# A change to a kernel

A Trainium2 kernel in raw Bass. Each change is traced through the code before it is run; then its result is given, and at the end why.

## The inputs

From the reference program:

~~~python
D_MODEL = 1024
BATCH = 1
SEQ = 1024
DEPTH = 1
MIX_W = D_MODEL
M_HEADS = 4
M_HEAD_DIM = MIX_W // (2 * M_HEADS)
M_W = M_HEADS * M_HEAD_DIM
M_CHUNK = 128
CONV_K = 5
N_GATE = 4 * M_HEADS
A_HEADS = 4
A_V_DIM = (MIX_W - M_W) // A_HEADS
A_NOPE = A_V_DIM
A_ROPE = A_NOPE // 2
A_W = A_HEADS * A_V_DIM
Q_LORA = 3 * D_MODEL // 8
KV_LORA = D_MODEL // 4
ROPE_BASE = 10000.0
Q_BLOCK = 128
N_GROUPS = 4
EXP_PER_GROUP = 8
N_EXPERTS = N_GROUPS * EXP_PER_GROUP
TOP_K = 2
D_EXPERT = D_MODEL // 2
MOE_BLOCK = 128
POS_OFFSET_MAX = 1024
LN_EPS = 1e-5
RMS_EPS = 1e-6
IN_SIZES = (M_W, M_W, M_W, M_W, N_GATE, Q_LORA, KV_LORA, A_ROPE)
N_IN = 4 * M_W + N_GATE + Q_LORA + KV_LORA + A_ROPE
kernel_name = 'hymba_mlstm_mla_hmoe_deepnorm_encoder'
_drawn_inputs = setup_inputs
def setup_inputs(seed: int = 0) -> dict:
    key = jax.random.key(seed)
    ks = iter(jax.random.split(key, 48))
    f32 = jnp.float32
    L, D = DEPTH, D_MODEL
    beta = (8.0 * DEPTH) ** -0.25
    def nrm(shape, scale):
        return scale * jax.random.normal(next(ks), shape, f32)
    x = nrm((BATCH, SEQ, D), 1.0)
    c = nrm((BATCH, D), 1.0)
    positions = (jnp.arange(SEQ, dtype=jnp.int32)[None, :]
                 + jax.random.randint(next(ks), (BATCH, 1), 0, POS_OFFSET_MAX, dtype=jnp.int32))
    fb = jnp.linspace(3.0, 6.0, M_HEADS, dtype=f32)
    zb = jnp.zeros((M_HEADS,), f32)
    gate_base = jnp.stack([zb, fb, zb, fb])
    return {
        'x': x,
        'c': c,
        'positions': positions,
        'w_ada': nrm((L, D, 6 * D), 0.5 * D ** -0.5),
        'b_ada': nrm((L, 6 * D), 0.02),
        'w_in': nrm((L, D, N_IN), D ** -0.5),
        'conv_w': nrm((L, CONV_K, 2 * M_W), CONV_K ** -0.5),
        'conv_b': nrm((L, 2 * M_W), 0.02),
        'gate_b': gate_base[None] + nrm((L, 4, M_HEADS), 0.1),
        'mh_norm_g': 1.0 + nrm((L, M_W), 0.02),
        'q_norm_g': 1.0 + nrm((L, Q_LORA), 0.02),
        'kv_norm_g': 1.0 + nrm((L, KV_LORA), 0.02),
        'w_uq': nrm((L, Q_LORA, A_HEADS * (A_NOPE + A_ROPE)), Q_LORA ** -0.5),
        'w_ukv': nrm((L, KV_LORA, A_HEADS * (A_NOPE + A_V_DIM)), KV_LORA ** -0.5),
        'attn_norm_g': 1.0 + nrm((L, A_W), 0.02),
        'w_out': nrm((L, MIX_W, D), beta * MIX_W ** -0.5),
        'ln1_g': 1.0 + nrm((L, D), 0.02),
        'ln1_b': nrm((L, D), 0.02),
        'w_rg': nrm((L, D, N_GROUPS), D ** -0.5),
        'b_rg': nrm((L, N_GROUPS), 0.01),
        'w_re': nrm((L, D, N_EXPERTS), D ** -0.5),
        'b_re': nrm((L, N_EXPERTS), 0.01),
        'w_gate': nrm((L, N_EXPERTS, D, D_EXPERT), D ** -0.5),
        'w_up': nrm((L, N_EXPERTS, D, D_EXPERT), D ** -0.5),
        'w_down': nrm((L, N_EXPERTS, D_EXPERT, D), beta * D_EXPERT ** -0.5),
        'ln2_g': 1.0 + nrm((L, D), 0.02),
        'ln2_b': nrm((L, D), 0.02),
    }
def setup_inputs(seed=0):
    import zlib
    import numpy as np
    out = dict(_drawn_inputs(seed))
    spreads = {}
    factors = {'conv_b': 8.0,
     'mh_norm_g': 22.0,
     'q_norm_g': 8.0,
     'kv_norm_g': 4.097,
     'attn_norm_g': 14.253,
     'b_rg': 8.0,
     'b_re': 5.828,
     'ln2_g': 7.73,
     'ln2_b': 7.83}
    for name, (base, spread) in spreads.items():
        noise = np.random.default_rng([zlib.crc32(name.encode()), seed]).standard_normal(out[name].shape)
        drawn = base * np.exp(spread * noise) if base else spread * noise
        out[name] = jnp.asarray(drawn.astype(out[name].dtype))
    for name, factor in factors.items():
        out[name] = (out[name] * factor).astype(out[name].dtype)
    return out
~~~

## The kernel

This version passes the check below. Parts that the changes do not touch are left out, as marked.

~~~python
from contextlib import ExitStack, contextmanager
import numpy as np
import concourse.bass as bass
from concourse import mybir
F32 = mybir.dt.float32
I32 = mybir.dt.int32
ALU = mybir.AluOpType
ACT = mybir.ActivationFunctionType
AX = mybir.AxisListType.X
P = 128
D = 1024
T = 1024
TT = T // P
KD = D // P
H = 4
HD = 128
QL, KVL, RO = 384, 256, 64
NTOK = 1744
E, EG, NG = 32, 8, 4
FE = 512
# ... lines 21 to 27 left out
EARLY = 2 * D // 512
# ... lines 29 to 35 left out
PC = 256
C_ID, C_UFW, C_UBW, C_E127, C_E0, C_ONE, C_MFW, C_MBW, C_US = (i * P for i in range(9))
C_SUM = 9 * P
# ... lines 39 to 66 left out
        self.eng, self.sem, self.n, self.off = eng, sem, 0, 0
    def link(self, ins):
        ins.then_inc(self.sem, 1)
        self.n += 1
        self.eng.wait_ge(self.sem, self.off + self.n if self.n else self.off)
# ... lines 72 to 87 left out
class Kernel:
    def __init__(self, nc, ins, out):
        self.nc, self.i, self.out = nc, ins, out
        self.ctx = ExitStack()
        self.live = []
        self.scratch_dram()
    def sb(self, name, shape, dt=F32, ctx=None):
        return (ctx or self.ctx).enter_context(self.nc.sbuf_tensor(name, shape, dt))
    def sem(self, name):
        self.live.append(self.nc.alloc_semaphore(name=name))
        return self.live[-1]
    def clear_semaphores(self):
        self.nc.clear_and_free_semaphores(self.live)
        self.nc.all_engine_barrier()
        self.live = []
    def scratch_dram(self):
        d = lambda n, s, dt=F32: self.nc.dram_tensor(n, s, dt, kind="Internal").ap()
        self.u2d = d("u2_rows", (T, D))
        self.x1d = d("x1_rows", (T, D))
        self.ybuf = d("expert_rows", (2 * T, D))
        self.md = d("m_rows_by_head", (2, H, T))
        self.ad, self.bd = d("a_rows_by_head", (2 * H * T,)), d("log_f_sums", (2 * TT * H,))
    def build(self):
        nc = self.nc
        with self.ctx:
            self.ps = self.ctx.enter_context(nc.psum_tensor("ps", [P, 8, 512], F32))
            self.cst = self.sb("cst", [P, C_END])
            self.gate2 = self.sb("gate2", [P, D])
            self.lg = self.sb("logits", [P, TT, NG + E])
            self.br = self.sb("b_router", [P, NG + E])
            with ExitStack() as mix:
# ... lines 119 to 124 stand in the diff
                by_tile = lambda at, n: self.lat_in[:, TT * at:TT * (at + n)].rearrange("p (t n) -> p t n", t=TT)
                self.cq, self.ckv, self.kr = by_tile(0, QL), by_tile(QL, KVL), by_tile(QL + KVL, RO)
                self.gt = self.sb("gates", [P, TT, 16], ctx=mix)
                self.uT = self.sb("uT", [P, KD, T], ctx=mix)
                with ExitStack() as up:
                    self.vaug = self.sb("vaug", [P, TT, H, HD + 1], ctx=up)
                    with ExitStack() as first:
                        self.ca = self.sb("c_act", [P, KD], ctx=up)
                        self.wt = self.sb("w_in_tok", [P, KD, NTOK], ctx=first)
                        self.s_wqk = [self.sem(f"w_qk_loaded{j}") for j in range(2)]
                        self.w_qk = self.mod[:, 2:4, :].rearrange("p j (k n) -> p j k n", k=KD)
                        self.project_tokens()
                    self.qkT = self.sb("qkT", [P, 8, T], ctx=up)
                    self.project_channels(up)
                    self.mlstm(up)
                self.clear_semaphores()
                self.s_wo = self.sem("w_out_loaded")
                self.wo = self.uT[:]
                self.oa = self.lat_in[:, 0:TT * H * HD].rearrange("p (t n) -> p t n", t=TT)
                self.attention()
                self.output_projection()
            self.clear_semaphores()
# ... lines 147 to 151 left out
    def project_tokens(self):
        nc, ps, cst, mod = self.nc, self.ps, self.cst, self.mod
        s_const, s_c, s_cact, s_brow = self.sem("const_loaded"), self.sem("c_loaded"), self.sem("c_activated"), self.sem("b_ada_loaded")
        s_w = [self.sem(f"w_ada_loaded{n}") for n in range(EARLY)]
        s_mm, s_part, s_col, s_bcol, s_mod = (self.sem(n) for n in ("mod_partial", "mod_partial_copied", "mod_columns", "b_ada_turned", "mod_ready"))
# ... lines 157 to 162 left out
        s_v, s_one = self.sem("proj_dve"), self.sem("ones_col")
# ... lines 164 to 171 left out
        with ExitStack() as x, nc.Block() as block:
            cc = self.sb("c_cols", [P, KD], ctx=x)
            brow = self.sb("b_ada_rows", [32, P], ctx=x)
            part = mod[:, 4, :].rearrange("p (j n) -> p j n", j=2)
# ... lines 176 to 185 left out
            def _(sp):
                sp.dma_start(cc[:], self.i["c"].rearrange("(p k) -> p k", k=KD)).then_inc(s_c, 16)
                sp.dma_start(xs[:, 0], x_t[0]).then_inc(s_x[0], 16)
                for n in range(EARLY):
                    sp.dma_start(w[n], w_ada[:, :, n * 512:n * 512 + 512]).then_inc(s_w[n], 16)
# ... lines 191 to 201 left out
            def _(pool):
                nc.gpsimd.memset(self.vaug[:, :, :, HD:HD + 1], 1.0).then_inc(s_one, 1)
            @block.vector
            def _(dve):
# ... lines 206 to 226 left out
                def values(t):
                    dve.wait_ge(s_g[0], t + 1)
                    nc.vector.tensor_copy(self.vaug[:, t, :, 0:HD], ps[:, 2, :].rearrange("p (h d) -> p h d", h=H)).then_inc(s_e[0], 1)
# ... lines 230 to 250 left out
            def _(act):
# ... lines 252 to 254 left out
                nc.scalar.activation(ca[:], cc[:], ACT.Silu).then_inc(s_cact, 1)
                def partial(n):
                    act.wait_ge(s_mm, n + 1)
                    if n > 1:
                        act.wait_ge(s_col, n - 1)
                    nc.scalar.copy(part[:, n % 2], ps[:, 2 + n % 2, :]).then_inc(s_part, 1)
                def std(t):
                    act.wait_ge(s_var, t + 1)
                    nc.scalar.activation(ve[:, 1:2], ve[:, 0:1], ACT.Sqrt).then_inc(s_std, 1)
# ... lines 264 to 272 left out
                def latents(t):
                    act.wait_ge(s_g[3], t + 1)
                    nc.scalar.copy(self.ckv[:, t, :], ps[:, 5, 0:256])
                    nc.scalar.copy(self.kr[:, t, :], ps[:, 5, 256:320]).then_inc(s_e[3], 1)
# ... lines 277 to 289 left out
            def _(pe):
                def partial(n):
                    if n > 1:
                        pe.wait_ge(s_part, n - 1)
                    pe.wait_ge(s_w[n], 16)
                    for k in range(KD):
                        j = 32 * (k % 4)
                        mm = nc.tensor.matmul(ps[j:j + 32, 2 + n % 2, :], ca[:, k:k + 1].to_broadcast([P, 32]), w[n][:, k, :],
                                              start=k < 4, stop=k >= 4)
                    mm.then_inc(s_mm, 1)
                def columns(n):
                    pe.wait_ge(s_part, n + 1)
                    for c in range(4):
                        o = ps[:, 6, n * 4 + c:n * 4 + c + 1]
                        mm = nc.tensor.matmul(o, part[:, n % 2, c * P:(c + 1) * P], self.c(C_SUM, 1), start=True, stop=True)
                    mm.then_inc(s_col, 1)
                def turn(t):
# ... lines 307 to 310 left out
                    for k in range(KD):
                        mm = nc.tensor.transpose(ps[:, k // 4, (k % 4) * P:(k % 4 + 1) * P], xn[:, t % 2, k * P:(k + 1) * P], ident)
                    mm.then_inc(s_tr, 1)
                def products(t, groups):
# ... lines 315 to 317 left out
                    for g in groups:
# ... lines 319 to 323 left out
                        for k in range(KD):
                            mm = nc.tensor.matmul(ps[:, 2 + g, 0:n], self.uT[:, k, t * P:(t + 1) * P], wt[:, k, c0:c0 + n],
                                                  start=k == 0, stop=k == KD - 1)
                        mm.then_inc(s_g[g], 1)
# ... lines 328 to 345 left out
    def project_channels(self, up):
        nc, ps = self.nc, self.ps
        s_w = self.s_wqk
        s_mm = [self.sem(f"qk_product{j}") for j in range(2)]
        s_raw = [self.sem(f"qk_raw{j}") for j in range(2)]
        s_cv = [self.sem(f"qk_conv{j}") for j in range(2)]
        s_act = [self.sem(f"qk_silu{j}") for j in range(2)]
        s_cw, s_v, s_pad = self.sem("conv_w_loaded"), self.sem("conv_dve"), self.sem("conv_pad")
        s_pos, s_sq, s_ms, s_std, s_tr, s_sin = (self.sem(n) for n in ("pos_loaded", "lat_squared", "lat_var", "lat_std", "angles_reduced", "sines"))
        s_gb, s_nf, s_e, s_l, s_lf, s_b, s_a = (self.sem(n) for n in (
            "gate_b_loaded", "neg_abs_f", "exp_f", "ln_f", "log_f_ready", "b_product", "a_by_head"))
        s_at, s_atc, s_ast, s_rows, s_M, s_mst, s_mt = (self.sem(n) for n in (
            "a_turned", "a_rows_copied", "a_rows_stored", "a_rows_loaded", "M_rows_ready", "M_rows_stored", "M_tile_loaded"))
# ... lines 359 to 364 stand in the diff
        self.wg = self.sb("wg", [P, 2, TT, H], ctx=up)
        self.dec = self.sb("decay", [P, 2, TT, H], ctx=up)
        self.emm = self.sb("exp_neg_m", [P, 2, TT, H], ctx=up)
        self.mb0 = self.sb("m_spread", [P, 2, H, P], ctx=up)
        self.s_mb = [[self.sem(f"ml_m_spread{d}{j}") for j in range(2)] for d in range(2)]
        self.s_lw = [self.sem(f"w_ada_late_loaded{j}") for j in range(2)]
        self.w_late0 = self.mod[:, 0:2, :].rearrange("p a (k n) -> p (a k) n", n=PC)
        w_ada = self.i["w_ada"].rearrange("(p k) n -> p k n", k=KD)
        with ExitStack() as x, nc.Block() as block:
            w = self.w_qk
            raw = self.sb("qk_raw", [P, 2, T + 4], ctx=x)
            acc = self.sb("qk_acc", [P, 2, T], ctx=x)
            cw = self.sb("conv_w", [P, 8, 6], ctx=x)
# ... lines 378 to 389 left out
            mcol = self.sb("m_col", [P, 2, 2, TT, H], ctx=x)
            mend = self.sb("m_end", [P, 2, 2, TT, H], ctx=x)
            mg = self.gate2[:, 0:H * HD]
            flat = lambda a: a.rearrange("p d c h -> p (d c h)")
            gt5 = self.gt[:].rearrange("p c (d y h) -> p y d c h", d=2, y=2)
            qkf = self.qkT[:].rearrange("p k t -> p (k t)")
            sq = qkf[:, 0:TT * QL].rearrange("p (t n) -> p t n", t=TT)
# ... lines 397 to 403 left out
            def _(sp):
# ... lines 405 to 407 left out
                with nc.allow_non_contiguous_dma("small convolution weights"):
                    for tap in range(5):
                        sp.dma_start(cw[:, :, tap], self.i["conv_w"][tap].rearrange("(c p) -> p c", p=P)).then_inc(s_cw, 16)
                    sp.dma_start(cw[:, :, 5], self.i["conv_b"].rearrange("(c p) -> p c", p=P)).then_inc(s_cw, 16)
                sp.dma_start(mg, self.i["mh_norm_g"].partition_broadcast(P)).then_inc(s_mg, 16)
                def weights(c):
                    sp.wait_ge(s_mm[c % 2], c // 2)
                    sp.dma_start(w[:, c % 2], w_q[:, :, c * P:(c + 1) * P]).then_inc(s_w[c % 2], 16)
# ... lines 416 to 436 left out
                for d in range(2):
                    at = d * (TT - 1) * P
                    sp.dma_start(self.mb0[:, d], self.md[d][:, at:at + P].partition_broadcast(P)).then_inc(self.s_mb[d][0], 16)
                sp.dma_start(self.w_late0, w_ada[:, :, EARLY * 512:EARLY * 512 + PC]).then_inc(self.s_lw[0], 16)
            @block.gpsimd
            def _(pool):
                nc.gpsimd.memset(step[:], 0.0).then_inc(s_zero, 1)
                pool.wait_ge(s_mg, 16)
                nc.gpsimd.tensor_tensor(self.hm[:], self.hm[:], mg.unsqueeze(1).to_broadcast([P, TT, H * HD]), ALU.mult).then_inc(s_gm, 1)
                pool.wait_ge(s_gm, 1)
            @block.tensor
            def _(pe):
                m_ = nc.tensor
                def products(c):
                    j = c % 2
                    pe.wait_ge(s_w[j], 16 * (c // 2 + 1))
                    if c > 1:
                        pe.wait_ge(s_raw[j], c // 2)
                    for half in range(2):
# ... lines 456 to 462 stand in the diff
                    mm = m_.matmul(ps[:, 4, d * 32:d * 32 + 32], self.c(u), lf[:, d].rearrange("p c h -> p (c h)"), start=True, stop=True)
                mm.then_inc(s_b, 1)
                products(1)
                pe.wait_ge(s_a, 1)
                m_.matmul(ps[0:64, 5, P:P + 1], flat(lf[:]), self.c(C_ONE, 1), start=True, stop=True)
                m_.transpose(ps[0:64, 5, 0:P], ahc[:].rearrange("p d h c -> p (d h c)"), self.c(C_ID)).then_inc(s_at, 1)
# ... lines 469 to 471 left out
                m_.transpose(ps[:, 6, 0:64], mT[:], self.cst[0:64, C_ID:C_ID + 64]).then_inc(s_mc, 1)
                products(6)
                pe.wait_ge(s_mb, 1)
                for d, e in enumerate((C_E127, C_E0)):
                    mm = m_.matmul(ps[:, 7, d * 64:d * 64 + 64], self.c(e), mcol[:, :, d].rearrange("p q c h -> p q (c h)"), start=True, stop=True)
                mm.then_inc(s_mb2, 1)
                products(7)
            @block.scalar
            def _(act):
                a = nc.scalar
                a.activation(sq, self.cq[:], ACT.Square).then_inc(s_sq, 1)
                a.activation(sq2, self.ckv[:], ACT.Square).then_inc(s_sq, 1)
                act.wait_ge(s_nf, 1)
                a.activation(flat(nf[:]), flat(nf[:]), ACT.Exp).then_inc(s_e, 1)
                act.wait_ge(s_e, 1)
                a.activation(flat(nf[:]), flat(nf[:]), ACT.Ln, bias=1.0).then_inc(s_l, 1)
                act.wait_ge(s_ms, 1)
                a.activation(self.rlat[:], self.rlat[:], ACT.Sqrt).then_inc(s_std, 1)
# ... lines 490 to 509 stand in the diff
                v = nc.vector
                v.memset(raw[:, :, 0:2], 0.0).then_inc(s_pad, 1)
                v.memset(raw[:, :, T + 2:T + 4], 0.0).then_inc(s_pad, 1)
# ... lines 513 to 518 left out
                v.scalar_tensor_tensor(out=flat(nf[:]), in0=f, scalar=-1.0, in1=f, op0=ALU.mult, op1=ALU.min).then_inc(s_nf, 1)
# ... lines 520 to 533 left out
                v.scalar_tensor_tensor(out=flat(lf[:]), in0=f, scalar=0.0, in1=flat(nf[:]), op0=ALU.min, op1=ALU.subtract).then_inc(s_lf, 1)
# ... lines 535 to 538 left out
                v.tensor_scalar(self.rlat[:, 1], self.rlat[:, 1], 1.0 / KVL, RMS_EPS, ALU.mult, ALU.add).then_inc(s_ms, 1)
# ... lines 540 to 550 left out
                def convolved(c):
                    j = c % 2
                    dve.wait_ge(s_raw[j], c // 2 + 1)
                    if c > 1:
                        dve.wait_ge(s_act[j], c // 2)
                    ch.link(v.tensor_scalar(acc[:, j], raw[:, j, 0:T], cw[:, c, 0:1], cw[:, c, 5:6], ALU.mult, ALU.add))
                    for tap in range(1, 5):
                        op = v.scalar_tensor_tensor(out=acc[:, j], in0=raw[:, j, tap:tap + T], scalar=cw[:, c, tap:tap + 1],
                                                    in1=acc[:, j], op0=ALU.mult, op1=ALU.add)
                        if tap < 4:
# ... lines 561 to 566 stand in the diff
                    ch.link(v.tensor_tensor(flat(self.acol[:]), flat(g2[:, 0]), flat(bcol[:]), ALU.subtract))
                    v.tensor_copy(ahc[:], self.acol[:].rearrange("p d c h -> p d h c")).then_inc(s_a, 1)
                def turned():
# ... lines 570 to 577 left out
                def m_columns():
                    dve.wait_ge(s_mc, 1)
                    ch.link(v.tensor_copy(mcol[:, 1], ps[:, 6, 0:64].rearrange("p (d h c) -> p d c h", d=2, h=H)))
                    v.tensor_tensor(flat(mcol[:, 0]), flat(mcol[:, 1]), flat(bcol[:]), ALU.add).then_inc(s_mb, 1)
                def factors():
# ... lines 583 to 592 left out
                    op.then_inc(s_f, 1)
# ... lines 594 to 596 left out
                convolved(1)
                turned()
                convolved(2)
                convolved(3)
                maxima()
                convolved(4)
                convolved(5)
# ... lines 604 to 610 stand in the diff
        S = {n: [self.sem(f"ml_{n}{d}") for d in range(2)] for n in N}
        s_mb = self.s_mb
        s_v, s_c0 = self.sem("ml_dve"), self.sem("ml_state0")
        s_lw = self.s_lw
        s_lb = [self.sem(f"b_ada_late_loaded{r}") for r in range(4)]
# ... lines 616 to 621 stand in the diff
            mb = [self.mb0, mb1]
            cst8 = sb("Caug", [P, 2, H, HD + 1])
            den = sb("den", [P, 2, H])
            hn = HD + 1
            w_late = [self.w_late0, sb("w_ada_late", [P, KD, PC])[:]]
            part = sb("late_partial", [P, PC])
            late_rows = [self.mod[:, 2, :], self.mod[:, 3, :], self.mod[:, 4, :], self.gate2[:]]
            late = lambda n: late_rows[n // 4][:, n % 4 * PC:(n % 4 + 1) * PC]
            HALVES = [(i, d) for i in range(TT) for d in range(2)]
# ... lines 631 to 633 left out
            def _(sp):
                def modulation(n):
                    if n > 1:
                        sp.wait_ge(s_lp, n - 1)
                    at = EARLY * 512 + n * PC
                    sp.dma_start(w_late[n % 2], w_ada[:, :, at:at + PC]).then_inc(s_lw[n % 2], 16)
                def maxima(i, d):
                    if i > 1:
                        sp.wait_ge(S["mm"][d], i - 1)
                        sp.wait_ge(S["a"][d], i - 1)
                    sp.dma_start(mb[i % 2][:, d], self.md[d][:, cols(i, d)].partition_broadcast(P)).then_inc(s_mb[d][i % 2], 16)
# ... lines 645 to 651 left out
                maxima(*HALVES[4])
                maxima(*HALVES[5])
                for k in range(len(HALVES) - 2):
                    modulation(k + 2)
                    if k + 6 < len(HALVES):
# ... lines 657 to 662 stand in the diff
                def decays(i, d):
                    c = chunk(i, d)
                    act.wait_ge(s_mb[d][i % 2], 16 * (i // 2 + 1))
                    if i > 0:
                        act.wait_ge(S["q"][d], i)
                    for h in range(H):
                        op = a.activation(ab[:, d, h, :], mb[i % 2][:, d, h, :], ACT.Exp, bias=self.mext[:, d, c + 1, h:h + 1], scale=-1.0)
                    op.then_inc(S["a"][d], 1)
                    act.wait_ge(S["mm"][d], i + 1)
# ... lines 672 to 688 left out
                for k in range(len(HALVES)):
                    if k + 3 < len(HALVES):
                        decays(*HALVES[k + 3])
                    act.wait_ge(s_lp, k + 1)
                    if k > 0:
                        act.wait_ge(s_ls, k)
                    a.copy(part[:], ps[:, 7, 0:PC]).then_inc(s_lpc, 1)
# ... lines 696 to 698 left out
            def _(pe):
# ... lines 700 to 743 left out
                def partial(n):
# ... lines 745 to 750 left out
                    m.then_inc(s_lp, 1)
                def spread(n):
                    pe.wait_ge(s_lpc, n + 1)
                    t.matmul(ps[:, 7, PC:2 * PC], self.c(C_SUM), part[:], start=True, stop=True).then_inc(s_ls, 1)
# ... lines 755 to 770 left out
            def _(dve):
# ... lines 772 to 774 left out
                def masked(i, d):
                    dve.wait_ge(s_mb[d][i % 2], 16 * (i // 2 + 1))
                    if i > 0:
                        dve.wait_ge(S["p"][d], i)
                    v.tensor_tensor(w[:, d], mb[i % 2][:, d], self.c((C_MFW, C_MBW)[d]).unsqueeze(1).to_broadcast([P, H, P]), ALU.add).then_inc(S["mm"][d], 1)
# ... lines 780 to 789 left out
                def rows(i, d):
# ... lines 791 to 797 left out
                    v.tensor_tensor(self.hdir[:, d, c:c + 1, :].rearrange("p a (b h e) -> p (a b) h e", b=2, h=2),
                                    po[:, :, :, 0:HD], den4.to_broadcast([P, 2, 2, HD]), ALU.mult).then_inc(S["h"][d], 1)
# ... lines 800 to 822 left out
                for k, (i, d) in enumerate(HALVES):
# ... lines 824 to 829 left out
                    if k + 2 < len(HALVES):
                        weighted(*HALVES[k + 2])
                modulated(len(HALVES) - 1)
    def attention(self):
        with ExitStack() as at:
            self.latent_projections(at)
# ... lines 836 to 842 stand in the diff
        self.qnT = self.sb("qnT", [P, TT + 1, H, P], ctx=at)
        self.qrT = self.sb("qrT", [P, TT + 1, 2, P], ctx=at)
        self.knT = self.sb("knT", [P, H, T], ctx=at)
        self.krT = self.sb("krT", [P, T], ctx=at)
        self.va = self.sb("va", [P, TT, H * HD], ctx=at)
        s_cen, s_sq, s_var, s_std = (self.sem(n) for n in ("mln_centred", "mln_squared", "mln_var", "mln_std"))
# ... lines 849 to 861 stand in the diff
            tmp = self.sb("qr_tmp", [P, H, 32], ctx=x)
# ... lines 863 to 872 stand in the diff
                nc.gpsimd.memset(self.qrT[:, TT:TT + 1], 0.0)
            @block.vector
            def _(dve):
                v = nc.vector
                ch = Chain(dve, s_v)
                for s in (s_kne, s_qrot):
                    dve.sem_inc(s, 1)
                def norm(t):
# ... lines 881 to 883 left out
                    v.tensor_tensor(tn[:, QL:QL + KVL].unsqueeze(1), self.ckv[:, bass.ds(t, 1), :],
                                    self.rlat[:, 1, bass.ds(t, 1)].unsqueeze(2).to_broadcast([P, 1, KVL]), ALU.mult).then_inc(s_n, 1)
                def rotate(t):
                    dve.wait_ge(s_kn, t + 1)
                    v.tensor_copy(self.knT[:, :, bass.ds(t * P, P)], ps[:, 3, :].rearrange("p (h t) -> p h t", h=H)).then_inc(s_kne, 1)
                    dve.wait_ge(s_qr, t + 1)
# ... lines 890 to 899 left out
                    v.tensor_tensor(qr[:, :, 32:64], qr[:, :, 32:64], tmp[:], ALU.add).then_inc(s_qrot, 1)
                def centred(t):
                    ch.link(v.tensor_tensor(hf(t), hf(t), hb(t), ALU.add))
                    ch.link(v.tensor_reduce(sm[:, 0], hf(t), AX, ALU.add))
                    ch.link(v.tensor_scalar_mul(sm[:, 0], sm[:, 0], 1.0 / HD))
                    v.tensor_tensor(hf(t), hf(t), bc(sm[:, 0]), ALU.subtract).then_inc(s_cen, 1)
                    dve.wait_ge(s_cen, t + 1)
                def variance(t):
                    dve.wait_ge(s_sq, t + 1)
                    ch.link(v.tensor_reduce(sm[:, 1], sq, AX, ALU.add))
                    v.tensor_scalar(sm[:, 1], sm[:, 1], 1.0 / HD, LN_EPS, ALU.mult, ALU.add).then_inc(s_var, 1)
                def gated(t):
                    dve.wait_ge(s_std, t + 1)
                    ch.link(v.reciprocal(sm[:, 1], sm[:, 1]))
# ... lines 914 to 934 stand in the diff
                def turned(t, j):
                    act.wait_ge(s_tr, t + 2)
                    for l in range(NL):
                        op = a.mul(cT[:, j, l, :], ps[:, l // 4, (l % 4) * P:(l % 4 + 1) * P], gg[:, l:l + 1])
                    op.then_inc(s_cT, 1)
                    a.copy(self.krT[:, bass.ds(t * P, P)], ps[:, NL // 4, (NL % 4) * P:(NL % 4 + 1) * P]).then_inc(s_tre, 1)
                def copies(t):
                    act.wait_ge(s_qn, t + 1)
                    a.copy(self.qnT[:, bass.ds(t, 1)], ps[:, 2, :].rearrange("p (a h t) -> p a h t", a=1, h=H)).then_inc(s_qne, 1)
                    act.wait_ge(s_va, t + 1)
                    a.copy(self.va[:, bass.ds(t, 1), :], ps[:, 5, :].rearrange("p (a n) -> p a n", a=1)).then_inc(s_vae, 1)
                    act.wait_ge(s_qrt, t + 2)
                    a.copy(self.qrT[:, bass.ds(t, 1)], ps[:, 6, 0:2 * P].rearrange("p (a b t) -> p a b t", a=1, b=2)).then_inc(s_qrte, 1)
                def squared(t):
                    act.wait_ge(s_cen, t + 1)
                    if t > 0:
                        act.wait_ge(s_var, t)
                    a.activation(sq, hf(t), ACT.Square).then_inc(s_sq, 1)
                def std(t):
# ... lines 954 to 974 stand in the diff
                    pe.wait_ge(s_kr, t + 1)
                    pe.wait_ge(s_tre, t + 1)
                    for j in range(NL + 1):
                        m = m_.transpose(ps[:, j // 4, (j % 4) * P:(j % 4 + 1) * P], tn[:, j * P:(j + 1) * P], ident)
# ... lines 979 to 995 stand in the diff
                        for k in range(nq):
                            m = m_.matmul(ps[:, 2, h * P:(h + 1) * P], wq[:, k, h * 192:h * 192 + P], cT[:, j, k, :],
                                          start=k == 0, stop=k == nq - 1)
                    m.then_inc(s_qn, 1)
                    pe.wait_ge(s_vae, t + 1)
                    for k in range(KVL // P):
                        m = m_.matmul(ps[:, 5, :], cT[:, j, nq + k, :], wkv[:, k, :].rearrange("p (h e) -> p h e", h=H)[:, :, HD:],
                                      start=k == 0, stop=k == KVL // P - 1)
                    m.then_inc(s_va, 1)
                    pe.wait_ge(s_qrot, t + 2)
# ... lines 1006 to 1015 left out
    def attend(self):
        nc, ps = self.nc, self.ps
        s_q, s_S, s_nm, s_p, s_t, s_td, s_ta, s_o, s_oe, s_v = (self.sem(n) for n in (
            "q_tile", "pair_scores", "neg_max", "probs", "probs_turned", "pT_dve", "pT_act", "attn_out", "attn_copied", "att_dve"))
        with ExitStack() as x, nc.Block() as block:
# ... lines 1021 to 1032 left out
            def _(pe):
                m_ = nc.tensor
# ... lines 1035 to 1073 left out
            def _(act):
                a = nc.scalar
                a.copy(qs[:], self.qnT[:, 0])
                a.copy(qrs[:], self.qrT[:, 0]).then_inc(s_q, 1)
                def exponent(n, j):
                    act.wait_ge(s_nm, n + 1)
                    a.activation(pb[:, j, :], ps[:, 2 * j:2 * j + 2, :].rearrange("p a b -> p (a b)"), ACT.Exp,
                                 bias=nm[:, j:j + 1], scale=ASCALE, accum_out=rs[:, j:j + 1]).then_inc(s_p, 1)
                def turned(n, j):
                    act.wait_ge(s_t, n + 1)
                    if j == 0:
                        a.copy(pT[:, 0, 4:8, :], ps[:, 5, :].rearrange("p (k t) -> p k t", k=4)).then_inc(s_ta, 1)
                    else:
                        a.copy(pT[:, 1].rearrange("p k t -> p (k t)"), ps[:, 4:6, :].rearrange("p a b -> p (a b)")).then_inc(s_ta, 1)
                with act.Fori(0, TT) as t:
                    for g in range(2):
# ... lines 1090 to 1093 left out
                        if g == 0:
                            act.wait_ge(s_S, t * 2 + 2)
                            a.copy(qs[:], self.qnT[:, bass.ds(t + 1, 1)].rearrange("p a h t -> p (a h) t"))
                            a.copy(qrs[:], self.qrT[:, bass.ds(t + 1, 1)].rearrange("p a h t -> p (a h) t")).then_inc(s_q, 1)
# ... lines 1098 to 1131 left out
    def output_projection(self):
        nc, ps, mod = self.nc, self.ps, self.mod
        s_x, s_w, s_ag, s_row, s_v, s_osq, s_oms, s_ostd, s_oan = (self.sem(n) for n in (
# ... lines 1135 to 1141 left out
        with ExitStack() as x, nc.Block() as block:
# ... lines 1143 to 1160 left out
            def _(sp):
# ... lines 1162 to 1165 left out
                with nc.allow_non_contiguous_dma("narrow router weights"):
                    sp.dma_start(wr[:, :, 0:NG], self.i["w_rg"].rearrange("(p k) n -> p k n", p=P)).then_inc(s_w, 16)
                    sp.dma_start(wr[:, :, NG:], self.i["w_re"].rearrange("(p k) n -> p k n", p=P)).then_inc(s_w, 16)
# ... lines 1169 to 1180 left out
            def _(act):
                a = nc.scalar
                def squared(t):
                    if t > 0:
                        act.wait_ge(s_osq, t)
                    a.activation(sqh[:], self.oa[:, t, :], ACT.Square, accum_out=ro[:, t:t + 1]).then_inc(s_osq, 1)
                def turned(t):
                    for half in range(2):
# ... lines 1189 to 1191 left out
                        a.copy(hT[:, t % 2, 4 * half:4 * half + 4, :].rearrange("p k t -> p (k t)"), ps[:, half, :]).then_inc(s_hT, 1)
# ... lines 1193 to 1198 left out
                def u2_turned(t):
# ... lines 1200 to 1202 left out
                    a.copy(uT[:].rearrange("p k t -> p (k t)"), ps[:, 4:6, :].rearrange("p a b -> p (a b)")).then_inc(s_uT, 1)
                def logits(t):
                    act.wait_ge(s_l, t + 1)
                    a.copy(self.lg[:, t, :], ps[:, 6, 0:NG + E]).then_inc(s_le, 1)
# ... lines 1207 to 1227 left out
            def _(pe):
                m_ = nc.tensor
# ... lines 1230 to 1254 left out
                def logits(t):
# ... lines 1256 to 1258 left out
                    else:
                        pe.wait_ge(s_w, 32)
# ... lines 1261 to 1278 left out
            def _(dve):
                v = nc.vector
                ch = Chain(dve, s_v)
                def attn_rows(t0, t1, n):
                    dve.wait_ge(s_osq, t1)
                    v.tensor_scalar(ro[:, t0:t1], ro[:, t0:t1], 1.0 / (H * HD), RMS_EPS, ALU.mult, ALU.add).then_inc(s_oms, 1)
# ... lines 1285 to 1325 left out
    def experts(self):
        nc, ps, ctx = self.nc, self.ps, self.ctx
        s_v, s_d, s_e, s_d2, s_e2, s_A, s_rank, s_cols, s_rows, s_tbl = (self.sem(n) for n in (
# ... lines 1329 to 1332 left out
        s_w = [self.sem(f"{n}_loaded") for n in ("w_gate", "w_up", "w_down")]
# ... lines 1334 to 1348 left out
        s_cv, s_var, s_std, s_o, s_st = (self.sem(n) for n in ("cb_dve", "varC", "stdC", "out_ready", "out_stored"))
# ... lines 1350 to 1352 left out
        with ExitStack() as x, nc.Block() as block:
            sb = lambda n, s, dt=F32: self.sb(n, s, dt, ctx=x)
            wg, wu = sb("w_gate_sb", [P, 2, KD, FE]), sb("w_up_sb", [P, 2, KD, FE])
# ... lines 1356 to 1495 left out
            def _(pe):
                m_ = nc.tensor
# ... lines 1498 to 1817 left out
~~~

## The check

Each version is built for the chip and then run in the instruction-level simulator with its race detector on. The run must end, and the outputs must be finite and agree with the reference within bounds. A version can fail by a data race, a semaphore race, a deadlock, NaN or inf, wrong values, a read of memory that it has not written, or a refusal by the build. The simulator fills memory that was never written with NaN and refuses most reads of bytes that still belong to an earlier tile.

## Change 1, to the kernel above

~~~diff
--- before.py
+++ after.py
@@ -119,6 +119,7 @@
                 self.mod = self.sb("mod", [P, 5, D], ctx=mix)
                 self.rlat = self.sb("lat_rstd", [P, 2, TT], ctx=mix)
                 self.tab = self.sb("sin_cos", [P, 2, TT, 32], ctx=mix)
+                self.lat_g = self.sb("lat_g", [P, QL // P + KVL // P], ctx=mix)
                 self.kr2 = self.sb("kr_rotated", [P, TT, 2, RO], ctx=mix)
                 self.hm = self.sb("mlstm_rows", [P, TT, H * HD], ctx=mix)
                 self.lat_in = self.sb("lat_in", [P, TT * (QL + KVL + RO)], ctx=mix)
@@ -359,6 +360,8 @@
         s_mc, s_mb, s_mb2, s_f, s_fin, s_zero = (self.sem(n) for n in (
             "M_columns_turned", "m_copied", "m_end_spread", "factors_in", "factors_out", "steps_cleared"))
         s_mg, s_gm = self.sem("mh_g_loaded"), self.sem("gate_gain_ready")
+        s_lmm, s_lraw, s_lcv = (self.sem(n) for n in ("qk_last_product", "qk_last_raw", "qk_last_conv"))
+        SPLIT = [(0, T // 2 - 2), (T // 2 - 2, T)]
         w_q = self.i["w_in"].rearrange("(k p) n -> p k n", p=P)
         self.acol = self.sb("a_col", [P, 2, TT, H], ctx=up)
         self.mext = self.sb("m_prev", [P, 2, TT + 2, H], ctx=up)
@@ -456,7 +459,10 @@
                         for k in range(KD):
                             mm = m_.matmul(ps[:, 2 * j + half, :], w[:, j, k, :], self.uT[:, k, half * 512:half * 512 + 512],
                                            start=k == 0, stop=k == KD - 1)
-                    mm.then_inc(s_mm[j], 1)
+                        if c == 7:
+                            mm.then_inc(s_lmm, 1)
+                    if c < 7:
+                        mm.then_inc(s_mm[j], 1)
                 products(0)
                 pe.wait_ge(s_lf, 1)
                 for d, u in enumerate((C_UFW, C_UBW)):
@@ -490,20 +496,27 @@
                 act.wait_ge(s_tr, 1)
                 a.activation(self.tab[:], self.tab[:], ACT.Sin).then_inc(s_sin, 1)
                 act.wait_ge(s_pad, 2)
-                for c in range(8):
+                for c in range(7):
                     j = c % 2
                     act.wait_ge(s_mm[j], c // 2 + 1)
                     if c > 1:
                         act.wait_ge(s_cv[j], c // 2)
                     a.copy(raw[:, j, 2:T + 2], ps[:, 2 * j:2 * j + 2, :].rearrange("p a b -> p (a b)")).then_inc(s_raw[j], 1)
-                    if c == 7:
-                        act.wait_ge(s_mb, 1)
-                        a.activation(flat(self.emm[:]), flat(mcol[:, 0]), ACT.Exp, scale=-1.0).then_inc(s_fin, 1)
-                        act.wait_ge(s_f, 1)
-                        a.activation(flat(self.wg[:]), flat(self.wg[:]), ACT.Exp).then_inc(s_fin, 1)
-                        a.activation(flat(self.dec[:]), flat(self.dec[:]), ACT.Exp).then_inc(s_fin, 1)
                     act.wait_ge(s_cv[j], c // 2 + 1)
                     a.activation(self.qkT[:, c, :], acc[:, j, :], ACT.Silu).then_inc(s_act[j], 1)
+                act.wait_ge(s_cv[1], 3)
+                act.wait_ge(s_lmm, 1)
+                a.copy(raw[:, 1, 2:T // 2 + 2], ps[:, 2, :]).then_inc(s_lraw, 1)
+                act.wait_ge(s_mb, 1)
+                a.activation(flat(self.emm[:]), flat(mcol[:, 0]), ACT.Exp, scale=-1.0).then_inc(s_fin, 1)
+                act.wait_ge(s_f, 1)
+                a.activation(flat(self.wg[:]), flat(self.wg[:]), ACT.Exp).then_inc(s_fin, 1)
+                a.activation(flat(self.dec[:]), flat(self.dec[:]), ACT.Exp).then_inc(s_fin, 1)
+                act.wait_ge(s_lmm, 2)
+                a.copy(raw[:, 1, T // 2 + 2:T + 2], ps[:, 3, :]).then_inc(s_lraw, 1)
+                for n, (t0, t1) in enumerate(SPLIT):
+                    act.wait_ge(s_lcv, n + 1)
+                    a.activation(self.qkT[:, 7, t0:t1], acc[:, 1, t0:t1], ACT.Silu).then_inc(s_act[1], 1)
             @block.vector
             def _(dve):
                 ch = Chain(dve, s_v)
@@ -561,6 +574,19 @@
                             ch.link(op)
                     op.then_inc(s_cv[j], 1)
                     dve.wait_ge(s_cv[j], c // 2 + 1)
+                def convolved_last():
+                    dve.wait_ge(s_act[1], 3)
+                    for n, (t0, t1) in enumerate(SPLIT):
+                        dve.wait_ge(s_lraw, n + 1)
+                        part = acc[:, 1, t0:t1]
+                        ch.link(v.tensor_scalar(part, raw[:, 1, t0:t1], cw[:, 7, 0:1], cw[:, 7, 5:6], ALU.mult, ALU.add))
+                        for tap in range(1, 5):
+                            op = v.scalar_tensor_tensor(out=part, in0=raw[:, 1, t0 + tap:t1 + tap], scalar=cw[:, 7, tap:tap + 1], in1=part,
+                                                        op0=ALU.mult, op1=ALU.add)
+                            if tap < 4:
+                                ch.link(op)
+                        op.then_inc(s_lcv, 1)
+                        dve.wait_ge(s_lcv, n + 1)
                 def columns():
                     dve.wait_ge(s_b, 1)
                     ch.link(v.tensor_copy(flat(bcol[:]), ps[:, 4, 0:64]))
@@ -604,7 +630,7 @@
                 m_columns()
                 convolved(6)
                 factors()
-                convolved(7)
+                convolved_last()
     def mlstm(self, up):
         nc, ps = self.nc, self.ps
         N = ("mm", "w", "a", "sc", "kt", "p", "kw", "q", "o", "cm", "h", "cn")
@@ -616,6 +642,8 @@
         s_lp, s_lpc, s_ls, s_late = (self.sem(n) for n in ("late_partial", "late_partial_copied", "late_spread", "late_ready"))
         w_ada = self.i["w_ada"].rearrange("(p k) n -> p k n", k=KD)
         self.hdir = self.uT[:].rearrange("p (d a) (c n) -> p d (a c) n", d=2, c=2)
+        self.s_gg, self.s_wkv = self.sem("lat_g_loaded"), self.sem("w_ukv_loaded")
+        self.wkv = self.mod[:, 0:2, :]
         with ExitStack() as x, nc.Block() as block:
             sb = lambda n, s: self.sb(n, s, ctx=x)
             mb1, w, ab, p, q, kw = (sb(n, [P, 2, H, P]) for n in ("m_spread_odd", "W", "ab", "pT", "qs", "kw"))
@@ -657,6 +685,11 @@
                         maxima(*HALVES[k + 6])
                     if k % 4 == 1 and k // 4 < 3:
                         bias(k // 4 + 1)
+                with nc.allow_non_contiguous_dma("gains with a channel to a partition"):
+                    sp.dma_start(self.lat_g[:, 0:QL // P], self.i["q_norm_g"].rearrange("(k p) -> p k", p=P)).then_inc(self.s_gg, 16)
+                    sp.dma_start(self.lat_g[:, QL // P:], self.i["kv_norm_g"].rearrange("(k p) -> p k", p=P)).then_inc(self.s_gg, 16)
+                sp.wait_ge(s_lp, len(HALVES) - 1)
+                sp.dma_start(self.wkv, self.i["w_ukv"].rearrange("(k p) n -> p k n", p=P)).then_inc(self.s_wkv, 16)
             @block.scalar
             def _(act):
                 a = nc.scalar
@@ -836,7 +869,7 @@
             self.attend()
     def latent_projections(self, at):
         nc, ps = self.nc, self.ps
-        s_w, s_gg, s_v = self.sem("w_lat_loaded"), self.sem("lat_g_loaded"), self.sem("lat_dve")
+        s_w, s_wkv, s_gg, s_v = self.sem("w_uq_loaded"), self.s_wkv, self.s_gg, self.sem("lat_dve")
         s_n, s_kr, s_tr, s_cT, s_tre = (self.sem(n) for n in ("lat_normed", "kr_tile", "lat_transposed", "latT_ready", "krT_copied"))
         s_qn, s_kn, s_qr, s_va = (self.sem(n) for n in ("qn_product", "kn_product", "qr_product", "va_product"))
         s_qne, s_kne, s_qrot, s_vae, s_qrt, s_qrte = (self.sem(n) for n in ("qn_copied", "kn_copied", "qr_rotated", "va_copied", "qr_transposed", "qrT_copied"))
@@ -849,13 +882,13 @@
         NL = QL // P + KVL // P
         with ExitStack() as x, nc.Block() as block:
             wq = self.sb("w_uq", [P, QL // P, H * (HD + RO)], ctx=x)[:]
-            wkv = self.sb("w_ukv", [P, KVL // P, H * 2 * HD], ctx=x)[:]
-            sq = self.mod[:, 0, 0:H * HD].rearrange("p (h e) -> p h e", h=H)
+            wkv = self.wkv
+            sq = self.sb("mln_sq", [P, H, HD], ctx=x)[:]
             sm = self.sb("mln_sum", [P, 2, H], ctx=x)
             by_head = lambda ap: ap.rearrange("p (h e) -> p h e", h=H)
             hf, hb, hm = (lambda t: by_head(self.hdir[:, 0, t, :])), (lambda t: by_head(self.hdir[:, 1, t, :])), (lambda t: by_head(self.hm[:, t, :]))
             bc = lambda ap: ap.unsqueeze(2).to_broadcast([P, H, HD])
-            gg = self.sb("lat_g", [P, NL], ctx=x)
+            gg = self.lat_g
             tn = self.sb("lat_tile", [P, QL + KVL + 2 * RO], ctx=x)
             cT = self.sb("latT", [P, 2, NL, P], ctx=x)
             qr = self.sb("qr_tile", [P, H, RO], ctx=x)
@@ -863,10 +896,6 @@
             @block.sync
             def _(sp):
                 sp.dma_start(wq, self.i["w_uq"].rearrange("(k p) n -> p k n", p=P)).then_inc(s_w, 16)
-                sp.dma_start(wkv, self.i["w_ukv"].rearrange("(k p) n -> p k n", p=P)).then_inc(s_w, 16)
-                with nc.allow_non_contiguous_dma("gains with a channel to a partition"):
-                    sp.dma_start(gg[:, 0:QL // P], self.i["q_norm_g"].rearrange("(k p) -> p k", p=P)).then_inc(s_gg, 16)
-                    sp.dma_start(gg[:, QL // P:NL], self.i["kv_norm_g"].rearrange("(k p) -> p k", p=P)).then_inc(s_gg, 16)
             @block.gpsimd
             def _(pool):
                 nc.gpsimd.memset(self.qnT[:, TT:TT + 1], 0.0)
@@ -914,21 +943,22 @@
                     ch.link(v.tensor_tensor(hf(t), hf(t), bc(sm[:, 1]), ALU.mult))
                     v.tensor_tensor(hm(t), hm(t), hf(t), ALU.mult)
                 norm(0)
+                centred(0)
+                variance(0)
                 for t in range(TT):
                     if t + 1 < TT:
                         norm(t + 1)
-                    if t > 0:
-                        gated(t - 1)
-                    centred(t)
+                    gated(t)
+                    if t + 1 < TT:
+                        centred(t + 1)
                     rotate(t)
-                    variance(t)
-                gated(TT - 1)
+                    if t + 1 < TT:
+                        variance(t + 1)
             @block.scalar
             def _(act):
                 a = nc.scalar
                 for s in (s_qne, s_vae, s_tre, s_qrte):
                     act.sem_inc(s, 1)
-                act.wait_ge(s_gg, 32)
                 def key_tile(t):
                     act.wait_ge(s_tr, t + 1)
                     a.copy(tn[:, QL + KVL:].rearrange("p (a b c) -> p a b c", a=1, b=2), self.kr2[:, bass.ds(t, 1)]).then_inc(s_kr, 1)
@@ -954,21 +984,24 @@
                     act.wait_ge(s_var, t + 1)
                     a.activation(sm[:, 1], sm[:, 1], ACT.Sqrt).then_inc(s_std, 1)
                 key_tile(0)
+                squared(0)
+                act.wait_ge(s_gg, 32)
                 turned(0, 0)
+                std(0)
                 for t in range(TT):
                     if t + 1 < TT:
                         key_tile(t + 1)
                         turned(t + 1, (t + 1) % 2)
-                    squared(t)
+                        squared(t + 1)
                     copies(t)
-                    std(t)
+                    if t + 1 < TT:
+                        std(t + 1)
             @block.tensor
             def _(pe):
                 m_ = nc.tensor
                 ident = self.c(C_ID)
                 pe.sem_inc(s_tr, 1)
                 pe.sem_inc(s_qrt, 1)
-                pe.wait_ge(s_w, 32)
                 nq = QL // P
                 def turn(t):
                     pe.wait_ge(s_n, t + 1)
@@ -979,17 +1012,19 @@
                     m.then_inc(s_tr, 1)
                 def products1(t, j):
                     pe.wait_ge(s_cT, t + 1)
-                    pe.wait_ge(s_qrot, t + 1)
-                    for k in range(nq):
-                        m = m_.matmul(ps[:, 4, 0:H * RO], cT[:, j, k, :], wq[:, k, :].rearrange("p (h e) -> p h e", h=H)[:, :, HD:],
-                                      start=k == 0, stop=k == nq - 1)
-                    m.then_inc(s_qr, 1)
+                    pe.wait_ge(s_wkv, 16)
                     pe.wait_ge(s_kne, t + 1)
                     for h in range(H):
                         for k in range(KVL // P):
                             m = m_.matmul(ps[:, 3, h * P:(h + 1) * P], wkv[:, k, h * 256:h * 256 + P], cT[:, j, nq + k, :],
                                           start=k == 0, stop=k == KVL // P - 1)
                     m.then_inc(s_kn, 1)
+                    pe.wait_ge(s_w, 16)
+                    pe.wait_ge(s_qrot, t + 1)
+                    for k in range(nq):
+                        m = m_.matmul(ps[:, 4, 0:H * RO], cT[:, j, k, :], wq[:, k, :].rearrange("p (h e) -> p h e", h=H)[:, :, HD:],
+                                      start=k == 0, stop=k == nq - 1)
+                    m.then_inc(s_qr, 1)
                 def products2(t, j):
                     pe.wait_ge(s_qne, t + 1)
                     for h in range(H):
~~~

### Trace

1. The hunks in order.
 - build: new `lat_g` [128, 5] in `mix`.
 - project_channels: semaphores `s_lmm, s_lraw, s_lcv` and `SPLIT = [(0, 510), (510, 1024)]`.
 - PE: product 7 increments `s_lmm` once per half (banks 2 and 3) instead of `s_mm[1]`.
 - ACT: loop `range(7)`, then channel 7 in two copies and two Silus, with the exponentials between them.
 - DVE: `convolved_last` replaces `convolved(7)`.
 - mlstm: `self.s_gg`, `self.s_wkv`, and `self.wkv = self.mod[:, 0:2, :]`.
 - mlstm SP: two gain loads and the `w_ukv` load at the end of the queue.
 - latent_projections: `s_w` covers `w_uq` only; `s_wkv` and `s_gg` come from `self`; `sq` gets its own tile; the three loads are gone from SP.
 - latent DVE, ACT, PE: `centred`/`variance`/`squared`/`std` run one tile ahead, the gain wait moves, and the key product goes before the rope product.

2. Product 7. PE waits `s_w[1] >= 64` and `s_raw[1] >= 3` (copies of c=1, 3, 5), writes bank 2 and increments `s_lmm` to 1, then writes bank 3 and increments to 2. ACT reads `ps[:, 2, :]` after 1 and `ps[:, 3, :]` after 2. Could ACT read the bank that PE is writing? While PE fills bank 3, ACT reads only bank 2, a different bank, so no collision. `weights(7)` waits `s_mm[1] >= 3`, which products 1, 3 and 5 supply, so the missing fourth increment leaves that wait intact.

3. The raw edges. The first copy writes `raw[:, 1, 2:514]`, 512 elements. Part 0 reads from 0:510 up to tap 4, 4:514, so its last index is 513, already written. The second copy writes 514:1026, which no read of part 0 touches. Part 1 reads 510:1028, that is both copies plus the pad 1026:1028. ACT waits `s_cv[1] >= 3` before overwriting what convolution 5 read. Closed by the bounds.

4. acc. DVE waits `s_act[1] >= 3`, the Silu of c=5, before writing `acc[:, 1]`. The Silu of part 0 reads 0:510 while DVE writes 510:1024, and each Silu waits for `s_lcv` of its own part. The links order taps 0 to 3, and `dve.wait_ge(s_lcv, n + 1)` covers the last tap.

5. Is there a cycle with the exponentials? ACT waits `s_mb` (from `m_columns`) and `s_f` (from `factors`), both before `convolved_last` in DVE order. PE supplies `s_mb2` before `products(7)`. The second raw copy therefore always arrives. No cycle.

6. The `w_ukv` target. `mod[:, 0:2]` is `w_late[0]`, read by even `partial(n)`, the last being n=14. `s_lp` reaches 15 when partial 14 completes, and `sp.wait_ge(s_lp, len(HALVES) - 1)` waits for exactly 15. Matmuls complete in program order by the Trainium skill (TensorE), so the last one's increment covers the earlier reads. `late_rows` uses rows 2, 3, 4 and gate2. The shape [128, 2, 1024] matches 256 × 1024. The memory side holds.

7. The life of the two semaphores. mlstm runs `self.s_gg, self.s_wkv = self.sem("lat_g_loaded"), self.sem("w_ukv_loaded")`, and `sem` does `self.live.append(...)`. After `self.mlstm(up)` the build calls `self.clear_semaphores()`, which does `self.nc.clear_and_free_semaphores(self.live)` and then `self.live = []`. Do the two handles survive? Both are in `live`, so both are cleared and freed. Only then come `self.s_wo = self.sem("w_out_loaded")` and `attention()`, where `latent_projections` takes the old handles again. In the version before, `s_gg` and the `w_ukv` wait were created after this clear.

8. Is the clear ordered after the DMA increments? The printed mlstm additions contain no wait on either semaphore; the only waits are `act.wait_ge(s_gg, 32)` and `pe.wait_ge(s_wkv, 16)` in the next function, beyond the clear. The `w_ukv` load is 1 MiB, issued after partial 14, near the end of mlstm. The Trainium skill (DMA) says that the increments are written by the SDMA engines as their data lands, and that only the full 16 shows completion. An engine passing a barrier after SP issued the DMA does not wait for those writes. The clear and up to 16 increments of `s_wkv`, and up to 32 of `s_gg`, are thus unordered.

9. The possible outcomes. If all increments land before the clear, `s_gg` goes 32 → 0, nothing adds to it under that purpose again, and `act.wait_ge(s_gg, 32)` waits for ever. If some land after, the value is between 0 and the target, and the wait normally still hangs. If all land after, the wait passes. In addition the numbers are free, so `s_wo` or a semaphore made in `latent_projections` may receive one, and different increments may then meet a wait. Which number is handed out does not show in the printed code.

10. The remaining latent schedule. ACT: `key_tile(0)`, `squared(0)` waits `s_cen >= 1`, and DVE runs `centred(0)` straight after `norm(0)`; `variance(0)` waits `s_sq >= 1`. At t=0 `gated(0)` waits `s_std >= 1`, given after `turned(0, 0)`. `squared(1)` waits `s_cen >= 2` from `centred(1)` and `s_var >= 1`, then `copies(0)` follows. At t=7 the guards skip tile 8. `sm[:, 1]` is overwritten by `variance(t + 1)` only after `gated(t)`. Apart from the semaphores no cycle appears; some PE and DVE lines are left out here.

11. PE waits. `s_w` has one load and waits 16, and `s_wkv` waits 16 before the key product. The later value product reads `wkv` after that wait, and the later `wq` product in `products2` follows `pe.wait_ge(s_w, 16)`. The new `mln_sq` tile of 2 KiB replaces an 8 KiB `w_ukv` tile, so space does not grow at that point.

12. Weighing. The channel split and buffer reuse hold. The fault is the clear of `lat_g_loaded` and `w_ukv_loaded` between their loads and their waits. The unordered clear is present on every schedule and is met first, at the clear itself, before ACT or PE can block. The lost count, with a hang at `act.wait_ge(s_gg, 32)`, is the second fault and would show if the detector let the clear through. The forecast is a semaphore race, with deadlock the nearest alternative.

Verdict before the run: it fails with a semaphore race (chance of passing: 3 in 100).

### Result

The version failed with a semaphore race.

~~~text
SemaphoreRace: Pool (I-2754) clears semaphore 219:lat_g_loaded from 32 to 0 but is not ordered after these increments of it, which may then land after it:
  SP (I-1426) (incremented it to 16)
  SP (I-1427) (incremented it to 32)
~~~

## Trying a fix

Steps 7 and 8 found this: the Pool clear (I-2754) takes `lat_g_loaded` (219) from 32 to 0 with no wait behind either SP gain load (I-1426, I-1427). `w_ukv_loaded` shares the slip. A repair can keep both handles live past this clear, and list them for the clear after `output_projection`, which follows their waits.

~~~diff
--- before.py
+++ after.py
@@ -140,4 +140,5 @@
                     self.mlstm(up)
                 self.clear_semaphores()
+                self.live += [self.s_gg, self.s_wkv]
                 self.s_wo = self.sem("w_out_loaded")
                 self.wo = self.uT[:]
@@ -643,5 +644,5 @@
         w_ada = self.i["w_ada"].rearrange("(p k) n -> p k n", k=KD)
         self.hdir = self.uT[:].rearrange("p (d a) (c n) -> p d (a c) n", d=2, c=2)
-        self.s_gg, self.s_wkv = self.sem("lat_g_loaded"), self.sem("w_ukv_loaded")
+        self.s_gg, self.s_wkv = (nc.alloc_semaphore(name=n) for n in ("lat_g_loaded", "w_ukv_loaded"))
         self.wkv = self.mod[:, 0:2, :]
         with ExitStack() as x, nc.Block() as block:
~~~

The first clear no longer lists the two semaphores, so 32 and 16 survive to `act.wait_ge(s_gg, 32)` and `pe.wait_ge(s_wkv, 16)`. Those waits order the loads before the later clear, which now lists both. Each handle enters `live` once, and no tile is added. The residual risk is a fault in the reordered latent schedule, which the first error hid; its printed counts close, but some PE and DVE lines are left out. Chance of passing: 89 in 100.

The patched version passed the check.

The run confirms that both handles reach their waits with the counts intact, and that the reordered latent schedule hides no further fault in the simulator; the patched version was not run on a chip. The patch cures the fault: it leaves the two semaphores out of the first clear and adds them to `live` for the next one. It adds no wait, and the early loads, the split and the buffer reuse all stay.

## Why change 1 failed

The rule is the message's: a clear must be ordered after every earlier increment of its semaphore. In the version before the change, `lat_g_loaded` was created, loaded and waited for after this clear, and so was the semaphore of the `w_ukv` load; that kept the increments and the clear apart.

A chip would be harmed (not run): by the Trainium skill's DMA page the increments are writes by the SDMA engines as data lands. If they land before the clear, the count is lost and `act.wait_ge(s_gg, 32)` does not pass, unless a new owner of the freed number raises it, in which case the wait counts the wrong increments. If they land after, they go to a freed semaphore that a new owner may hold.

The trace in hindsight. The forecast of the trace was right, and steps 7 and 8 decided it. Recounted: `weights(7)` waits for 3, from products 1, 3 and 5; part 0 reads up to `raw` index 513, inside 2:514; the last even late load is 14, so the wait for 15 covers its reads; the `w_ukv` load is 256 × 1024 × 4 bytes, 1 MiB. The "from 32 to 0" of the message matches the first case of step 9, where the count is lost. The pass of the patched version supports, for the simulator, the channel split, the reuse of `mod[:, 0:2]` and the latent schedule of step 10, which rested partly on left-out lines. Step 9 left open which number is handed out again; in the patched version neither number is free while its wait is pending.

To carry over. When a prefetch is moved to an earlier phase, check whether a bulk clear and free of semaphores lies between its `then_inc` and its only wait; if so, leave the handle out of that clear, or move the wait before it; a wait left behind the clear would look for a count that is gone.
